# A change to a kernel

A Trainium2 kernel in Tile. Each change is traced through the code before it is run; then its result is given, and at the end why.

## The inputs

From the reference program:

~~~python
D_MODEL = 1024
BATCH = 1
SEQ = 1024
DEPTH = 1
MEM_LEN = 256
EPS = 1e-6
NEG_INF = -1e30
CONV_DIM = D_MODEL
CONV_KERNEL = 31
SSD_INNER = 2 * D_MODEL
SSD_HEAD_DIM = 64
SSD_HEADS = SSD_INNER // SSD_HEAD_DIM
SSD_GROUPS = 4
SSD_STATE = 128
SSD_CONV = 4
SSD_CHUNK = 128
SSD_XBC = SSD_INNER + 2 * SSD_GROUPS * SSD_STATE
ATTN_HEADS = 16
ATTN_KV_HEADS = 4
ATTN_HEAD_DIM = 64
ATTN_DIM = ATTN_HEADS * ATTN_HEAD_DIM
ATTN_KV_DIM = ATTN_KV_HEADS * ATTN_HEAD_DIM
ATTN_WINDOW = 128
ATTN_BLOCK = 128
REL_BUCKETS = 32
REL_MAX_DIST = 128
XATTN_HEADS = 4
XATTN_HEAD_DIM = D_MODEL // XATTN_HEADS
N_BRANCH = 3
MLP_HIDDEN = 4 * D_MODEL
OFF_CONV = 0
OFF_Z = OFF_CONV + 2 * CONV_DIM
OFF_XBC = OFF_Z + SSD_INNER
OFF_DT = OFF_XBC + SSD_XBC
OFF_Q = OFF_DT + SSD_HEADS
OFF_K = OFF_Q + ATTN_DIM
OFF_V = OFF_K + ATTN_KV_DIM
OFF_GATE = OFF_V + ATTN_KV_DIM
IN_COLS = OFF_GATE + N_BRANCH * D_MODEL
kernel_name = "hybrid_conv_ssd_swa_gated_trunk"
~~~

The reference program's inputs, by name, type and shape:

~~~text
x: float32 [1, 1024, 1024]
mem: float32 [1, 256, 1024]
rel_table: float32 [32, 16]
norm_mix: float32 [1, 1024]
w_in: float32 [1, 1024, 11808]
gate_bias: float32 [1, 3, 1024]
conv_dw_w: float32 [1, 31, 1024]
conv_dw_b: float32 [1, 1024]
conv_ln_g: float32 [1, 1024]
conv_ln_b: float32 [1, 1024]
w_conv_out: float32 [1, 1024, 1024]
ssd_conv_w: float32 [1, 4, 3072]
ssd_conv_b: float32 [1, 3072]
ssd_dt_bias: float32 [1, 32]
ssd_A_log: float32 [1, 32]
ssd_D: float32 [1, 32]
ssd_norm_g: float32 [1, 2048]
w_ssd_out: float32 [1, 2048, 1024]
attn_q_norm: float32 [1, 64]
attn_k_norm: float32 [1, 64]
attn_sinks: float32 [1, 16]
w_attn_out: float32 [1, 1024, 1024]
w_mix_out: float32 [1, 1024, 1024]
norm_xattn: float32 [1, 1024]
norm_mem: float32 [1, 1024]
w_xq: float32 [1, 1024, 1024]
w_xkv: float32 [1, 1024, 2048]
xattn_q_norm: float32 [1, 256]
xattn_k_norm: float32 [1, 256]
w_xo: float32 [1, 1024, 1024]
norm_mlp: float32 [1, 1024]
w_mlp_up: float32 [1, 1024, 4096]
w_mlp_down: float32 [1, 4096, 1024]
~~~

## The kernel

This version passes the check below. Parts that the changes do not touch are left out, as marked.

~~~python
import math
from contextlib import ExitStack
import numpy as np
import concourse.bass as bass
import concourse.tile as tile
from concourse import mybir
F32 = mybir.dt.float32
F32R = mybir.dt.float32r
AF = mybir.ActivationFunctionType
ALU = mybir.AluOpType
AX = mybir.AxisListType
PSUM = bass.MemoryType.PSUM
DRAM = bass.MemoryType.DRAM
P = 128
D = 1024
KT = D // P
T = 1024
NT = T // P
M = 256
EPS = 1e-6
NEG = -1e30
NTAP = 31
HPG = 8
# ... lines 24 to 42 left out
def trunk_kernel(tc, w_io):
# ... lines 44 to 46 left out
    with ctx:
        cpool = ctx.enter_context(tc.tile_pool(name="consts", bufs=1))
        wst = ctx.enter_context(tc.tile_pool(name="wstage", bufs=2))
        wp = ctx.enter_context(tc.tile_pool(name="wsplit", bufs=3))
        pg = ctx.enter_context(tc.tile_pool(name="pg", bufs=2, space=PSUM))
        pss = ctx.enter_context(tc.tile_pool(name="pss", bufs=4, space=PSUM))
        dram = ctx.enter_context(tc.tile_pool(name="scratch", bufs=1, space=DRAM))
        class Ordered:
            on = False
            def matmul(self, *a, **k):
                ins = nc.tensor.matmul(*a, **k)
                return tc.keep_in_program_order(ins) if self.on else ins
            def transpose(self, *a, **k):
                ins = nc.tensor.transpose(*a, **k)
# ... lines 61 to 66 left out
        def after(n, fn):
            side.append((steps_done[0] + n, fn))
        def step():
            steps_done[0] += 1
            owed[0] += pace[0]
            if owed[0] >= 1:
                owed[0] -= 1
                next(taps[0], 0)
            for i, (due, fn) in enumerate(side):
                if due <= steps_done[0]:
                    side.pop(i)
                    fn()
                    break
# ... lines 80 to 89 left out
        def C(name, i=0, n=1):
            o, w = _C[name]
            assert i + n <= w
            return cst[:, o + i:o + i + n]
# ... lines 94 to 107 left out
        d_h = dram.tile([8, P, T], F32, name="d_h")
# ... lines 109 to 111 left out
        def wslot(src, first=False, pool_=None, stage=None, tags=("wh", "wl")):
            with ExitStack() as e:
                if not first:
                    e.enter_context(tc.high_priority())
                st = (stage or wst).tile([P, 1024], F32, tag="ws", name="ws", bufs=2 if stage else None)
                if isinstance(src, list):
                    for n, part in enumerate(src):
                        nc.sync.dma_start(
                            st.rearrange("p (k n c) -> p k n c", k=2, n=2)[:, :, n, :],
                            part.rearrange("p (k c) -> p k c", c=256),
                        )
                else:
                    nc.sync.dma_start(st, src)
                wh = (pool_ or wp).tile([P, 1024], F32R, tag=tags[0], name="wh")
                wl = (pool_ or wp).tile([P, 1024], F32R, tag=tags[1], name="wl")
                act.copy(wh, st)
                pool.tensor_sub(wl, st, wh.bitcast(F32))
            return wh, wl
        def wpair(srcs, pool_):
            with tc.high_priority():
                wh = pool_.tile([P, 4, 512], F32R, tag="wh", name="wh2")
                wl = pool_.tile([P, 4, 512], F32R, tag="wl", name="wl2")
                for i, src in enumerate(srcs):
                    c = slice(i * 256, i * 256 + 256)
                    st = wst.tile([P, 1024], F32, tag="ws", name="ws")
# ... lines 137 to 141 left out
        def gemm_steps(slots, xh, xl, nk, pss_):
            for k in range(nk):
                wh, wl = slots(k)
                n = 0
                for stat, movs in ((wh, (xh, xl)), (wl, (xh,))):
                    for mv in movs:
                        for h in range(2):
                            sl = slice(h * 512, h * 512 + 512)
# ... lines 150 to 163 left out
        def ch_slots(src, first=False):
            wh, wl = wslot(src, first)
            return lambda k: (wh[:, k * P:(k + 1) * P], wl[:, k * P:(k + 1) * P])
        def gemm_tm(pss_, xh, xl, tts, slots, n):
            for k in range(KT):
                wh, wl = slots(k)
# ... lines 170 to 181 left out
        def tm_slots(src):
            pair = [wslot(src[i]) for i in range(2)]
            def at(k):
                wh, wl = pair[k // 4]
# ... lines 186 to 200 left out
        def token_rstd(pool_, acc, n, scale, eps, name):
            nt = n // P
            st = pss.tile([P, 512], F32, tag="s", name="ps_st")
            for t in range(nt):
                pe.matmul(st[:, t:t + 1], acc[:, t * P:(t + 1) * P], ones[:, 0:1], start=True, stop=True)
            return rsqrt_small(pool_, st[:, :nt], nt, scale, eps, name)
        def spread(pool_, r, n, name, out, dg=None):
            if dg is None:
                dg = pool_.tile([P, n], F32, tag=name + "_dg", name=name + "_dg")
            nt = n // P
            dve.tensor_mul(
                dg.rearrange("p (a b) -> p a b", b=P), ident.unsqueeze(1).to_broadcast([P, nt, P]),
                r.unsqueeze(2).to_broadcast([P, nt, P]),
            )
            for o in range(0, n, 512):
                po = pss.tile([P, 512], F32, tag="s", name="ps_bs")
                pe.matmul(po, ones, dg[:, o:o + 512], start=True, stop=True)
                act.copy(out[:, o:o + 512], po)
# ... lines 219 to 223 left out
        with ExitStack() as s1:
# ... lines 225 to 275 left out
            with ExitStack() as sc:
                xp = sc.enter_context(tc.tile_pool(name="xin", bufs=1))
                x2 = sc.enter_context(tc.tile_pool(name="xin2", bufs=2))
# ... lines 279 to 282 left out
                for k in range(KT):
# ... lines 284 to 293 left out
                    else:
                        sq = x2.tile([P, T], F32, tag="xsq", name="xsq")
# ... lines 296 to 303 left out
                for k in range(KT):
# ... lines 305 to 310 left out
                    else:
                        sq = x2.tile([P, M], F32, tag="msq", name="msq")
# ... lines 313 to 318 left out
                fps.append([pss.tile([P, 512], F32, tag="s", name="ps_s") for h in range(2)])
                for k in range(KT):
                    if k == KT - 1:
                        rx = token_rstd(xp, xacc, T, 1.0 / D, EPS, "xn")
                    for i in range(NRAW):
                        wh, wl = first[i](k)
                        for h in range(2):
                            sl = slice(h * 512, h * 512 + 512)
# ... lines 327 to 364 left out
                wk = sc.enter_context(tc.tile_pool(name="wkv", bufs=1))
                after(3, normalise)
                after(26, raw_gates)
                for s in range(4):
                    ps = pg.tile([P, T], F32, tag="g", name="ps_kv").rearrange("p (a b) -> p a b", b=512)
                    for kp in range(4):
                        wh, wl = wslot(
                            [w_io["w_xkv"][s * 2 + n, kp // 2][:, kp % 2 * 512:kp % 2 * 512 + 512] for n in range(2)],
                            pool_=wk if (s * 4 + kp) % 4 == 0 else None, stage=wk if kp % 2 else None,
# ... lines 374 to 419 left out
            taps[0] = convolve(taps_open.enter_context(tc.tile_pool(name="taps", bufs=1, side="right")))
            with ExitStack() as sc:
                w5 = sc.enter_context(tc.tile_pool(name="w512", bufs=3))
                tk = sc.enter_context(tc.tile_pool(name="tokens", bufs=2))
                def tm512(src, s, done):
                    ws = [wpair([src[s * 2 + i, h] for i in range(2)], w5) for h in range(2)]
                    for t2 in range(NT // 2):
                        ps = pg.tile([P, T], F32, tag="g", name="ps_tm").rearrange("p (a b) -> p a b", b=512)
                        for j in range(2):
                            tt = slice((t2 * 2 + j) * P, (t2 * 2 + j + 1) * P)
                            for k in range(KT):
                                wh, wl = (w[:, k % 4, :] for w in ws[k // 4])
                                pe.matmul(ps[:, j, :], uh[:, k, tt], wh, start=k == 0, stop=False)
                                pe.matmul(ps[:, j, :], uh[:, k, tt], wl, start=False, stop=False)
                                pe.matmul(ps[:, j, :], ul[:, k, tt], wh, start=False, stop=k == KT - 1)
                                if k % 2:
                                    step()
                        done(t2, ps)
                def heads_norm(tok, n):
                    sq = tk.tile([P, 2, n * 64], F32, tag="qsq", name="qsq", bufs=1)
                    act.activation(sq, tok, AF.Square)
                    ss = tk.tile([P, 2 * n], F32, tag=f"qss{n}", name="qss")
                    t4 = lambda ap: ap.rearrange("p a (h d) -> p (a h) d", d=64)
                    dve.tensor_reduce(ss, t4(sq), AX.X, ALU.add)
                    r = rsqrt_small(tk, ss, 2 * n, 1.0 / 64, EPS, f"qr{n}")
                    dve.tensor_mul(t4(tok), t4(tok), r.unsqueeze(2).to_broadcast([P, 2 * n, 64]))
                def to_channels(tok, n, dst, gcol, then):
# ... lines 447 to 457 left out
                    for j2 in range(n // 2):
                        after(TURN + j2, lambda j2=j2: piece(j2))
                def keys_values(t2, ps):
                    v = tk.tile([P, 2, 256], F32, tag="c4k", name="vtok")
                    act.copy(v, ps[:, :, 256:])
                    nc.sync.dma_start(d_v[t2 * 2:t2 * 2 + 2].rearrange("a p c -> p a c"), v)
# ... lines 464 to 467 left out
                    def dst():
                        kc.append(tk.tile([P, 2, 256], F32, tag="c4k", name="kch"))
                        return kc[0].rearrange("p j (a t) -> p j a t", a=2)
                    def store():
                        nc.sync.dma_start(d_k[:, :, t2 * 256:t2 * 256 + 256].rearrange("j p t -> p j t"), kc[0])
                    to_channels(tok, 2, dst, C("k_g"), store)
                qg8 = tk.tile([P, 1], F32, name="qg8", bufs=1)
                dve.tensor_scalar(qg8, C("q_g"), 0.125, None, ALU.mult)
                def queries_of(half):
                    def done(t2, ps):
# ... lines 478 to 481 left out
                        def dst():
                            if not qc:
                                qc.append(tk.tile([P, 2, 4, P], F32, tag="c4k", name="qch"))
                            return qc[0].rearrange("p a j t -> p j a t")
                        def store():
                            for a in range(2):
                                nc.sync.dma_start(d_q[t2 * 2 + a][:, half * 4:half * 4 + 4, :], qc[0][:, a, :, :])
                        to_channels(tok, 4, dst, qg8, store)
                    return done
                def z_of(g):
                    def done(t2, ps):
                        th = tk.tile([P, 2, 512], F32, tag="t4k", name="zth", bufs=3)
                        act.activation(th, ps, AF.Tanh, scale=0.5)
                        dve.scalar_tensor_tensor(th, th, 1.0, ps, ALU.add, ALU.mult)
                        nc.sync.dma_start(d_z[g * 4 + t2], th.rearrange("p a b -> p (a b)"))
# ... lines 497 to 501 left out
                nc.sync.dma_start(tb[:, 1, :], w_io["w_dt"])
# ... lines 503 to 506 left out
                def steps():
                    pdt = pg.tile([P, T], F32, tag="g", name="ps_dt")[:64]
                    for k in range(KT):
                        for mv in (UH, UL):
                            for h in range(2):
                                sl = slice(h * 512, h * 512 + 512)
                                pe.matmul(
                                    pdt[:, sl], tr[:, k, :], mv(k)[:, sl], start=k == 0 and mv is UH,
                                    stop=k == KT - 1 and mv is UL,
                                )
                        step()
                    dtT = tk.tile([P, T], F32, tag="t4k", name="dt_T", bufs=3)[:64]
                    act.copy(dtT, pdt)
                    after(4, lambda: softplus(dtT))
                def softplus(dtT):
# ... lines 522 to 531 left out
                    dve.tensor_add(v3, pd.rearrange("p (c h) -> p c h", h=32), row(C("dt_b", 0, 32)))
                    dve.tensor_scalar(z, v, -1.0, None, ALU.mult)
# ... lines 534 to 537 left out
                    dve.tensor_scalar(s, s, -1.0, None, ALU.mult)
# ... lines 539 to 544 left out
                    dve.tensor_scalar(z, q, 1.0 / (2 * NTERM + 1), 1.0 / (2 * NTERM - 1), ALU.mult, ALU.add)
# ... lines 546 to 550 left out
                    dve.scalar_tensor_tensor(dts, z, 2.0, v, ALU.mult, ALU.add)
                    aa = tb[:, 3, :32]
                    act.activation(aa, C("a_log", 0, 32), AF.Exp)
                    dve.scalar_tensor_tensor(
                        e.rearrange("p (c h) -> p c h", h=32), dts.rearrange("p (c h) -> p c h", h=32), -1.0,
                        row(aa), ALU.mult, ALU.mult,
                    )
                    after(32, sums)
                def sums():
# ... lines 560 to 563 left out
                    after(8, decays)
# ... lines 565 to 579 left out
                nc.sync.dma_start(rel, w_io["rel"])
# ... lines 581 to 591 left out
                after(8, distances)
                pace[0] = 0.6
                glu(1)
                tm512(w_io["w_kv"], 0, keys_values)
                glu(2)
                tm512(w_io["w_q"], 0, queries_of(0))
                glu(3)
                tm512(w_io["w_q"], 1, queries_of(1))
                glu(4)
                tm512(w_io["w_z"], 0, z_of(0))
                steps()
                glu(5)
                tm512(w_io["w_z"], 1, z_of(1))
                glu(6)
                tm512(w_io["w_z"], 2, z_of(2))
                glu(7)
                tm512(w_io["w_z"], 3, z_of(3))
                drain()
            with ExitStack() as sc:
                fs = sc.enter_context(ExitStack())
                ys = sc.enter_context(ExitStack())
                sp = ys.enter_context(tc.tile_pool(name="ssd", bufs=1, side="right"))
                fp = fs.enter_context(tc.tile_pool(name="fill", bufs=2))
# ... lines 615 to 621 left out
                def conv4(ct, out=None):
                    ps = gemm_ch(ch_slots(w_io["w_ch"][16 + ct]), UH, UL, KT, T)
# ... lines 624 to 626 left out
                    act.activation(a, v, AF.Identity, bias=C("c4_b", ct), scale=C("c4_w", ct * 4 + 3))
                    for s in range(1, 4):
                        dve.scalar_tensor_tensor(
                            a[:, s:], v[:, :T - s], C("c4_w", ct * 4 + 3 - s), a[:, s:], ALU.mult, ALU.add
# ... lines 631 to 633 left out
                    dve.scalar_tensor_tensor(out, v, 1.0, a, ALU.add, ALU.mult)
                    return out
                def to_tok(src, dst, behind=None):
# ... lines 637 to 641 left out
                    for o in range(2):
                        after(TURN_TOK + o, lambda o=o: piece(o))
                def cb_of(ctt, o):
                    pcb = pss.tile([P, 512], F32, tag="s", name="ps_cb")
                    for i in range(4):
                        tk = slice((o * 4 + i) * P, (o * 4 + i + 1) * P)
# ... lines 648 to 652 left out
                def core(g, ctt):
# ... lines 654 to 666 left out
                    def prepare(c):
                        hs = slice(c * 32 + g * HPG, c * 32 + (g + 1) * HPG)
# ... lines 669 to 671 left out
                        dve.tensor_mul(h3(xd), h3(xtok[:, c, :]), hb(dts[:, hs]))
                        xe = None
                        if c < NT - 1:
                            xe = fp.tile([P, GCOL], F32, tag="xe", name="xe")
                            pool.tensor_mul(h3(xe), h3(xtok[:, c, :]), hb(dtd[:, hs]))
                        pool.tensor_mul(h3(xtok[:, c, :]), h3(xtok[:, c, :]), hb(C("d_skip", g * HPG, HPG)))
# ... lines 678 to 683 left out
                def run(g, ctt, ops, exps, prepare):
# ... lines 685 to 687 left out
                    for c in range(NT):
                        fill(3)
                        hs = slice(c * 32 + g * HPG, c * 32 + (g + 1) * HPG)
# ... lines 691 to 693 left out
                        if c:
                            if c < NT - 1:
                                dec = fp.tile([P, GCOL], F32, tag="dec", name="dec", bufs=1)
                                pool.tensor_mul(h3(dec), h3(state), hb(cdec[:, hs]))
# ... lines 698 to 713 left out
                        if c:
                            yo = fp.tile([P, GCOL], F32, tag="yo", name="yo", bufs=1)
                            dve.tensor_mul(h3(yo), h3(pyo), hb(ecs[:, hs]))
# ... lines 717 to 721 left out
                def finish(g):
                    s1_ = sp.tile([P, NT], F32, tag="yss1", name="yss1")
                    for t2 in range(NT // 2):
                        zt = sp.tile([P, T], F32, tag="zt", name="zt", bufs=2).rearrange("p (a b) -> p a b", b=512)
                        nc.sync.dma_start(zt, d_z[g * 4 + t2].rearrange("p (a b) -> p a b", b=512))
                        y = xtok[:, t2 * 2:t2 * 2 + 2, :]
                        dve.tensor_mul(y, y, zt)
                        for j in range(2):
                            t = t2 * 2 + j
                            junk = sp.tile([P, GCOL], F32, tag="yjunk", name="yjunk")
                            act.activation(junk, y[:, j, :], AF.Square, accum_out=s1_[:, t:t + 1])
                    r = rsqrt_small(sp, s1_, NT, 1.0 / GCOL, 4 * EPS, "yr")
                    for tt in range(NT):
                        dve.tensor_scalar(xtok[:, tt, :], xtok[:, tt, :], r[:, tt:tt + 1], None, ALU.mult)
                    yts = {}
                    def piece(j, o):
# ... lines 738 to 741 left out
                        act.activation(yts[j][:, o * 512:(o + 1) * 512], ps, AF.Copy, scale=C("norm_g", g * 4 + j))
                        turned_y.append((g * 4 + j, o))
                        if o:
                            nc.sync.dma_start(d_yb[g * 4 + j], yts[j])
                    for j in range(4):
                        for o in range(2):
                            after(TURN_Y + j * (4 if g < 3 else 2) + o, lambda j=j, o=o: piece(j, o))
# ... lines 749 to 751 left out
                def turn_b(ctt):
                    to_tok(bt, btok)
                    for o in range(2):
                        after(TURN_TOK + o, lambda o=o: cb_of(ctt, o))
# ... lines 756 to 758 left out
                for g in range(4):
# ... lines 760 to 765 left out
                    for c in range(2):
                        after(2 + 4 * c, lambda c=c: do.exps(c))
# ... lines 768 to 778 left out
                ap_ = sc.enter_context(tc.tile_pool(name="attn", bufs=1))
                nsink = ap_.tile([P, 16], F32, name="nsink")
                dve.tensor_scalar(nsink, C("sinks", 0, 16), -1.0, None, ALU.mult)
# ... lines 782 to 803 left out
                at = sc.enter_context(tc.tile_pool(name="attn2", bufs=2))
                def scores(n, half):
# ... lines 806 to 811 left out
                    for p2 in range(2):
                        if p2:
                            yield
                        banks = [pss.tile([P, 512], F32, tag="s", name="ps_lg") for j in range(2)]
                        for q in range(2):
                            pr = p2 * 2 + q
                            for j in range(2):
                                kv = slice(j * 64, j * 64 + 64)
                                pe.matmul(
                                    banks[j][:, q * 256:q * 256 + kn], qn[n][kv, half * 4 + pr, :],
# ... lines 822 to 833 left out
                    sk = slice(half * 8, half * 8 + 8)
                    dve.scalar_tensor_tensor(nm, mx, -1.0, nsink[:, sk], ALU.mult, ALU.min)
# ... lines 836 to 848 left out
                    lgs.append(lg)
                    yield
                def turned(n, half, lg):
                    pTs = {}
                    pTl.append(pTs)
                    for b in range(1 if n == 0 else 0, 2):
                        for j in range(2):
                            pt = pss.tile([P, 512], F32, tag="s", name="ps_pt")
                            transposes(pt, [lg[:, pr * 2 + j, b * P:(b + 1) * P] for pr in range(4)])
                            pTs[b, j] = at.tile([P, 512], F32, tag="pT", name="pT", bufs=8)
                            act.copy(pTs[b, j], pt)
                        yield
# ... lines 861 to 877 left out
                for o in order[:2]:
                    for _ in scores(*o):
                        fill(1)
                fill(4)
                for i, o in enumerate(order):
                    pieces = [turned(*o, lgs[i]), scores(*order[i + 2]) if i + 2 < len(order) else iter(())]
                    for _ in range(2):
# ... lines 885 to 892 left out
        opa = ctx.enter_context(tc.tile_pool(name="opa", bufs=4))
        opb = ctx.enter_context(tc.tile_pool(name="opb", bufs=4))
        hp = ctx.enter_context(tc.tile_pool(name="h", bufs=1))
        ht = [hp.tile([P, T], F32, name=f"ht{i}") for i in range(KT)]
        def pair(pool_):
            return (
                pool_.tile([P, T], F32R, tag="oh", name="oh"), pool_.tile([P, T], F32R, tag="ol", name="ol"),
            )
        def split(pool_, src, scale=None):
            a, b = pair(pool_)
            if scale is None:
                act.copy(a, src)
                dve.tensor_sub(b, src, a.bitcast(F32))
            else:
                act.activation(a, src, AF.Copy, scale=scale)
                dve.scalar_tensor_tensor(b, src, scale, a.bitcast(F32), ALU.mult, ALU.subtract)
            return a, b
# ... lines 910 to 913 left out
        with ExitStack() as sc:
            mp = sc.enter_context(tc.tile_pool(name="merge", bufs=1))
            tp = sc.enter_context(tc.tile_pool(name="mtmp", bufs=2))
            merged = ht
            def load_split(srcs):
                out = []
                for k, s in enumerate(srcs):
                    if k % 3 < 2:
                        y = gp.tile([P, T], F32, tag="glu", name="yin")
                    else:
                        y = tp.tile([P, T], F32, tag="yin", name="yin", bufs=1)
                    nc.sync.dma_start(y, s)
                    out.append(split(opa if k < 4 else opb, y))
                return out
            def branch(parts, wsrc, gate0, first, between=None):
# ... lines 929 to 936 left out
                for i in range(KT):
# ... lines 938 to 943 left out
                    th = tp.tile([P, T], F32, tag="gth", name="gth")
                    nc.sync.dma_start(th, d_th[gate0 + i])
                    if first:
                        dve.scalar_tensor_tensor(merged[i], th, 1.0, ps, ALU.add, ALU.mult)
                    else:
                        dve.scalar_tensor_tensor(th, th, 1.0, ps, ALU.add, ALU.mult)
                        dve.tensor_add(merged[i], merged[i], th)
            branch(load_split([d_yb[i] for i in range(8)]), w_io["w_b0"], 8, True)
            yconv = mp.tile([P, KT, T], F32, name="yconv")
            acc = mp.tile([P, T], F32, name="ln_acc")
            for ct in range(8):
                nc.sync.dma_start(yconv[:, ct, :], d_cv[ct])
                if ct == 1:
                    pool.tensor_add(acc, yconv[:, 0, :], yconv[:, 1, :])
                elif ct > 1:
                    pool.tensor_add(acc, acc, yconv[:, ct, :])
            branch(load_split([d_yb[8 + i] for i in range(8)]), w_io["w_b1"], 8, False)
            onesd = mp.tile([P, P], F32, name="ones_d")
            dve.tensor_scalar(onesd, ones, 1.0 / D, None, ALU.mult)
            mean = mp.tile([P, T], F32, name="ln_mean")
            pr = mp.tile([P, T], F32, name="ln_r")
            def norm_step(i):
                if i == 1:
                    for h in range(2):
                        pm = pss.tile([P, 512], F32, tag="s", name="ps_mean")
                        pe.matmul(pm, onesd, acc[:, h * 512:h * 512 + 512], start=True, stop=True)
                        act.copy(mean[:, h * 512:h * 512 + 512], pm)
                    def centred(ct):
                        y = yconv[:, ct, :]
                        dve.tensor_sub(y, y, mean)
                        if ct == 0:
                            act.activation(acc, y, AF.Square)
                        else:
                            sq = tp.tile([P, T], F32, tag="lnsq", name="lnsq")
                            act.activation(sq, y, AF.Square)
                            pool.tensor_add(acc, acc, sq)
                    for ct in range(8):
                        after(2 + 3 * ct, lambda ct=ct: centred(ct))
                elif i == 5:
                    r = token_rstd(mp, acc, T, 1.0 / D, EPS, "ln")
                    after(4, lambda: spread(mp, r, T, "ln", pr, mean))
                    def scaled(ct):
                        y = yconv[:, ct, :]
                        dve.scalar_tensor_tensor(y, y, C("ln_g", ct), pr, ALU.mult, ALU.mult)
                        th = tp.tile([P, T], F32, tag="lnsq", name="lnth")
                        act.activation(th, y, AF.Tanh, bias=C("ln_b", ct), scale=0.5)
                        act.activation(y, y, AF.Identity, bias=C("ln_b", ct), scale=0.5)
                        dve.scalar_tensor_tensor(y, th, 1.0, y, ALU.add, ALU.mult)
                    for ct in range(8):
                        after(6 + 2 * ct, lambda ct=ct: scaled(ct))
            branch(load_split([d_yc[i] for i in range(8)]), w_io["w_c"], 16, False, norm_step)
            drain()
            parts = [split(opa if ct < 4 else opb, yconv[:, ct, :]) for ct in range(8)]
            branch(parts, w_io["w_a"], 0, False)
        gs.close()
        opc = ctx.enter_context(tc.tile_pool(name="opc", bufs=4))
        xr = ctx.enter_context(tc.tile_pool(name="xr", bufs=1))
        with tc.tile_pool(name="mix", bufs=2) as tp:
            parts = [split(opa if i < 4 else opb, ht[i], 0.5) for i in range(KT)]
            u2 = []
            acc = xr.tile([P, T], F32, tag="acc", name="h_acc")
            def squares(i):
                if i == 0:
                    act.activation(acc, ht[i], AF.Square)
                else:
                    sq = tp.tile([P, T], F32, tag="sq", name="h_sq")
                    act.activation(sq, ht[i], AF.Square)
                    pool.tensor_add(acc, acc, sq)
            for i in range(KT):
                ps = gemm_ch(ch_slots(w_io["w_mix"][i]), hi(parts), lo(parts), KT, T)
                xin = tp.tile([P, T], F32, tag="xin", name="xin")
                nc.sync.dma_start(xin, w_io["xT"][i])
                dve.tensor_add(ht[i], xin, ps)
                if i < 4:
                    u2.append(split(opc, ht[i], C("g_x", i)))
                squares(i)
            for i in range(4, KT):
                u2.append(split(opa, ht[i], C("g_x", i)))
        with ExitStack() as sc:
            qp = sc.enter_context(tc.tile_pool(name="xq", bufs=1))
            q2 = sc.enter_context(tc.tile_pool(name="xq2", bufs=2))
            rx, rx2 = [], []
            def factors():
                rx.append(token_rstd(xr, acc, T, 1.0 / D, EPS, "hx"))
                rx2.append(xr.tile([P, NT], F32, name="rx2"))
                dve.tensor_mul(rx2[0], rx[0], rx[0])
            after(2, factors)
            xg = qp.tile([P, 2], F32, name="xg")
            dve.tensor_scalar(xg, C("xq_g", 0, 2), 1.0 / 16, None, ALU.mult)
            def queries(h, inner=False):
                slots = tm_slots(w_io["w_xq"][h])
                qT = q2.tile([P, 2, T], F32, tag="xqT", name="xqT")
                if h == 0:
                    quads = [pg.tile([P, T], F32, tag="g", name="ps_tm").rearrange("p (a b) -> p a b", b=256) for o in range(2)]
                    for t0 in range(2):
                        tts = range(t0, NT, 2)
                        gemm_tm([quads[t // 4][:, t % 4, :] for t in tts], hi(u2), lo(u2), tts, slots, 256)
                for o in range(2):
                    ps = tm_quad(hi(u2), lo(u2), o, slots) if h else quads[o]
# ... lines 1043 to 1045 left out
                    for i in range(4):
                        junk = qp.tile([P, 256], F32, tag="xjunk", name="xjunk")
                        act.activation(junk, tok[:, i, :], AF.Square, accum_out=ss[:, i:i + 1])
                    rx_ = slice(o * 4, o * 4 + 4)
                    dve.tensor_mul(ss, ss, rx2[0][:, rx_])
                    r = rsqrt_small(q2, ss, 4, 1.0 / 256, EPS, "xr")
                    dve.tensor_mul(r, r, rx[0][:, rx_])
# ... lines 1053 to 1057 left out
                    for d in range(2):
                        after(TURN_XQ + d, lambda d=d, turn=turn: turn(d))
                return qT
            def attend(h, qT, outs, start):
# ... lines 1062 to 1069 left out
                def scores(t2):
                    ps = pss.tile([P, 512], F32, tag="s", name="ps_xl")
                    for j in range(2):
                        tt = t2 * 2 + j
# ... lines 1074 to 1078 left out
                    pr2 = slice(t2 * 2, t2 * 2 + 2)
# ... lines 1080 to 1083 left out
                    pps[t2] = pp
                    for j in range(2):
                        tt = t2 * 2 + j
# ... lines 1087 to 1092 left out
                def turn(t2):
                    if t2 % 2 == 0:
                        pTs[t2 // 2] = qp.tile([P, 2, 512], F32, tag="xpT", name="xpT")
                    pp = pps.pop(t2)
                    pt = pss.tile([P, 512], F32, tag="s", name="ps_xpt")
                    transposes(pt, [pp[:, j, b * P:(b + 1) * P] for b in range(2) for j in range(2)])
                    q_ = (t2 % 2) * 256
                    act.copy(pTs[t2 // 2][:, :, q_:q_ + 256], pt.rearrange("p (a b) -> p a b", b=256))
                def values(o, d):
                    po = pss.tile([P, 512], F32, tag="s", name="ps_xo")
                    for b in range(2):
                        pe.matmul(po, xv[:, b, d * P:d * P + P], pTs[o][:, b, :], start=b == 0, stop=b == 1)
                    a, b_ = outs[d]
                    sl = slice(o * 512, o * 512 + 512)
                    act.copy(a[:, sl], po)
                    dve.tensor_sub(b_[:, sl], po, a[:, sl].bitcast(F32))
                for at, fn, args in (
                    (0, scores, (0,)), (2, scores, (1,)), (5, turn, (0,)), (6, scores, (2,)), (7, turn, (1,)),
                    (8, scores, (3,)), (10, values, (0, 0)), (11, values, (0, 1)), (12, turn, (2,)), (13, turn, (3,)),
                    (15, values, (1, 0)), (16, values, (1, 1)),
                ):
                    after(start + at, lambda fn=fn, args=args: fn(*args))
            def project(parts, slot, i2, j):
                wh, wl = last_slot[0] = slot
                cols = lambda w, k: w[:, k * 256 + j * P:k * 256 + j * P + P]
                ps = gemm_ch(lambda k: (cols(wh, k), cols(wl, k)), hi(parts), lo(parts), 4, T)
                hv = ht[i2 * 2 + j]
                dve.tensor_add(hv, hv, ps)
            last_slot = [None]
            parts0 = [pair(opb) for _ in range(4)]
            qT = queries(0)
            qT1 = queries(1)
            attend(0, qT, parts0[:2], 0)
            qT = queries(2)
            attend(1, qT1, parts0[2:], 1)
            qT3 = queries(3)
            parts1 = [pair(opa) for _ in range(4)]
            attend(2, qT, parts1[:2], 2)
            attend(3, qT3, parts1[2:], 15)
            for i2 in range(4):
                project(parts0, wslot(w_io["w_xo"][0, i2]), i2, 0)
# ... lines 1134 to 1146 stand in the diff
        def slice_of(name, src):
            pool_, tag = next(spares)
            t = pool_.tile([P, 2, 512], F32R, tag=tag, name="blk")
# ... lines 1150 to 1196 stand in the diff
            dve.tensor_mul(q, q, q)
            rb = xr.tile([P, T], F32, tag="acc", name="rb")
            dg = opa.tile([P, T], F32, tag="ol", name="f_dg")
            f.append(rb)
# ... lines 1201 to 1207 stand in the diff
                nstat[0] += 1
                if n < 6:
                    t = wp.tile([P, 2, 512], F32R, tag=("wh", "wl")[n % 2], name="st")
                else:
                    t = opa.tile([P, 2, 512], F32R, tag="oh", name="st")
# ... lines 1213 to 1220 stand in the diff
                    for q in range(2):
                        w = (wst if q else mp).tile([P, 1024], F32, tag="ws", name="ws", bufs=2)
                        nc.sync.dma_start(w, w_io["w_up"][pr * 2 + q])
                        ws.append(w)
                    a11, a12, a21, a22 = ws[0][:, :512], ws[0][:, 512:], ws[1][:, :512], ws[1][:, 512:]
                    s1, s2, s3 = (mp.tile([P, 512], F32, tag="s", name="s", bufs=3) for _ in range(3))
                    dve.tensor_add(s1, a21, a22)
                    dve.tensor_sub(s2, s1, a11)
                    dve.tensor_sub(s3, a11, a21)
                    st = {}
                    srcs = {1: a11, 2: a12, 4: a22, 5: s1, 6: s2, 7: s3}
                    for j in order:
                        if j == 3:
                            dve.tensor_sub(s2, a12, s2)
                            st[j] = stationary(s2)
                        else:
                            st[j] = stationary(srcs[j])
                banks = {}
                names = {1: "x11", 2: "x21", 3: "x22", 4: "t4", 5: "t1", 6: "t2", 7: "t3"}
                ra, rb_ = (opa.tile([P, T], F32, tag="ol", name="r") for _ in range(2))
                p1 = mp.tile([P, 512], F32, tag="p1", name="p1", bufs=2)
                u2 = mp.tile([P, 512], F32, tag="u2", name="u2")
                u5 = mp.tile([P, 512], F32, tag="u5", name="u5")
                seen = set()
                def square(o):
                    dve.scalar_tensor_tensor(o, o, 0.0, o, ALU.max, ALU.mult)
                for j in order:
                    ps = banks[j] = pss.tile([P, 512], F32, tag="s", name="ps_up")
                    for k in range(4):
                        x = blocks[names[j]][k]
                        wh, wl = (st[j][:, h, k * P:(k + 1) * P] for h in range(2))
                        pe.matmul(ps, wh, x[:, 0, :], start=k == 0, stop=False)
                        pe.matmul(ps, wh, x[:, 1, :], start=False, stop=False)
                        pe.matmul(ps, wl, x[:, 0, :], start=False, stop=k == 3)
                        if k % 2:
                            step()
                    seen.add(j)
                    if j == 1:
                        act.copy(p1, ps)
                    if j in (1, 6) and {1, 6} <= seen:
                        dve.tensor_add(u2, p1, banks[6])
                    if j in (5, 6) and {5, 6} <= seen:
                        dve.tensor_add(u5, u2, banks[5])
                    if j == 7:
                        dve.tensor_add(u2, u2, ps)
                        o = rb_[:, 512:]
                        dve.tensor_add(o, u2, banks[5])
                        square(o)
                    if j == 2:
                        o = ra[:, :512]
                        dve.tensor_add(o, p1, ps)
                        square(o)
                    if j == 3:
                        o = ra[:, 512:]
                        dve.tensor_add(o, u5, ps)
                        square(o)
                        nc.sync.dma_start(d_r[pr * 2], ra)
                    if j == 4:
                        o = rb_[:, :512]
                        dve.tensor_add(o, u2, ps)
# ... lines 1281 to 1288 stand in the diff
                    if q < 2:
                        ps = pg.tile([P, T], F32, tag="g", name="ps_d")
                        outs.append([ps[:, :512], ps[:, 512:]])
                    else:
                        outs.append([pss.tile([P, 512], F32, tag="s", name="ps_d2") for h in range(2)])
                hs = []
                for blk in range(8):
                    slots = []
                    for i2 in range(2):
                        if blk % 2:
# ... lines 1299 to 1332 stand in the diff
def _tm(w):
    n = w.shape[1]
    return np.ascontiguousarray(w.reshape(2, 4, P, n // 256, 256).transpose(3, 0, 2, 1, 4)).reshape(n // 256, 2, P, 1024)
def _kb(w):
    k, n = w.shape
    return np.ascontiguousarray(w.reshape(k // 512, 4, P, n // 256, 256).transpose(0, 3, 2, 1, 4)).reshape(k // 512, n // 256, P, 1024)
def _cols(v):
    return np.ascontiguousarray(v.reshape(-1, P).T)
def _rows(v):
    return np.ascontiguousarray(np.broadcast_to(v.reshape(1, -1), (P, v.size)))
def _matrices():
    m = np.zeros((P, NMAT), np.float32)
    m[:, IDENT:IDENT + P] = np.eye(P)
    m[:, TRI:TRI + P] = np.triu(np.ones((P, P)))
    m[127, SEL:SEL + P] = 1
    m[:, ONES:ONES + P] = 1
    for i in range(P):
        dist = 127 - i
        if dist < 16:
            b = dist
        else:
            b = 16 + int(np.float32(np.log(np.float32(dist) / np.float32(16))) / np.float32(math.log(8.0)) * np.float32(16))
            b = min(b, 31)
        m[b, HOT + i] = 1
    return m
def pack(inputs):
    g = {k: np.asarray(v) for k, v in inputs.items()}
    w_in = g["w_in"][0]
    heads = lambda w, order: w.reshape(D, -1, 64)[:, order].reshape(D, -1)
    q = heads(w_in[:, 7200:8224], HEAD_ORDER)
    wc = g["w_attn_out"][0].reshape(16, 64, D)[HEAD_ORDER].reshape(D, D)
# ... lines 1364 to 1377 left out
    return {
# ... lines 1379 to 1389 left out
        "w_b0": _ch(g["w_ssd_out"][0][:D]),
        "w_b1": _ch(g["w_ssd_out"][0][D:]),
# ... lines 1392 to 1395 left out
        "w_xo": _kb(g["w_xo"][0]),
# ... lines 1397 to 1399 left out
def build(nc, packed):
    io = {k: nc.dram_tensor(k, v.shape, mybir.dt.from_np(v.dtype), kind="ExternalInput").ap() for k, v in packed.items()}
    io["outT"] = nc.dram_tensor("outT", (KT, P, T), F32, kind="ExternalOutput").ap()
    with tile.TileContext(nc) as tc:
        trunk_kernel(tc, io)
def kernel(**inputs):
# ... lines 1406 to 1411 left out
    out = r.results[0]["outT"]
    return np.ascontiguousarray(out.reshape(D, T).T).reshape(1, T, D)
~~~

## The check

Each version is built for the chip and then run in the instruction-level simulator with its race detector on. The run must end, and the outputs must be finite and agree with the reference within bounds. A version can fail by a data race, a semaphore race, a deadlock, NaN or inf, wrong values, a read of memory that it has not written, or a refusal by the build. The simulator fills memory that was never written with NaN and refuses most reads of bytes that still belong to an earlier tile. Tile gives a tile its slot at its first write; tiles of one tag take their slots in the order in which the code first writes them, while other ready work may be reordered; a deadlock over slots is found when the kernel is built.

## Change 1, to the kernel above

~~~diff
--- before.py
+++ after.py
@@ -1134,13 +1134,14 @@
                 project(parts0, last_slot[0], i2, 1)
             drain()
         def spare():
-            for pool_, tags, n in ((opc, ("oh", "ol"), 4), (opb, ("oh", "ol"), 4), (opd, ("sl",), 3)):
+            for pool_, tags, n in ((opc, ("oh", "ol"), 4), (opb, ("oh", "ol"), 4), (opd, ("sl",), 1)):
                 for tag in tags:
                     for _ in range(n):
                         yield pool_, tag
             for i in (0, 4, 1, 5, 2, 6, 3, 7):
                 yield hp, f"ht{i}"
-            yield opd, "sl"
+            for _ in range(3):
+                yield opd, "sl"
         opd = ctx.enter_context(tc.tile_pool(name="opd", bufs=4))
         spares = spare()
         blocks = {}
@@ -1150,47 +1151,9 @@
             act.copy(t[:, 0, :], src)
             dve.tensor_sub(t[:, 1, :], src, t[:, 0, :].bitcast(F32))
             blocks.setdefault(name, []).append(t)
-        acc = xr.tile([P, T], F32, tag="acc", name="h_acc3")
-        with tc.tile_pool(name="pre", bufs=2) as tp:
-            rbx = opd.tile([P, T], F32, tag="sl", name="rbx")
-            dg = tp.tile([P, T], F32, tag="sq", name="hx_dg", bufs=1)
-            after(0, lambda: spread(xr, rx[0], T, "hx", rbx, dg))
-            for kp in range(4):
-                if kp % 2 == 0:
-                    slots = [wslot(w_io["w_xo"][1, kp // 2 + 2 * q]) for q in range(2)]
-                vs = []
-                for q in range(2):
-                    i = kp + 4 * q
-                    project(parts1, slots[q], i // 2, kp % 2)
-                    nc.sync.dma_start(d_h[i], ht[i])
-                    v = tp.tile([P, T], F32, tag="v", name="v")
-                    dve.scalar_tensor_tensor(v, ht[i], C("g_mlp", i), rbx, ALU.mult, ALU.mult)
-                    vs.append(v)
-                    if i == 0:
-                        act.activation(acc, ht[i], AF.Square)
-                    else:
-                        sq = tp.tile([P, T], F32, tag="sq", name="sq", bufs=1)
-                        act.activation(sq, ht[i], AF.Square)
-                        pool.tensor_add(acc, acc, sq)
-                    lo_, hi_ = v[:, :512], v[:, 512:]
-                    if q == 0:
-                        slice_of("x11", lo_)
-                        t1 = tp.tile([P, 512], F32, tag="t1", name="t1", bufs=1)
-                        dve.tensor_sub(t1, hi_, lo_)
-                        slice_of("t1", t1)
-                t2, t3 = (tp.tile([P, 512], F32, tag="t", name="t") for _ in range(2))
-                b12, (b21, b22) = vs[0][:, 512:], (vs[1][:, :512], vs[1][:, 512:])
-                dve.tensor_sub(t2, b22, t1)
-                slice_of("t2", t2)
-                slice_of("x21", b21)
-                slice_of("x22", b22)
-                dve.tensor_sub(t3, b22, b12)
-                slice_of("t3", t3)
-                dve.tensor_sub(t2, b21, t2)
-                slice_of("t4", t2)
         f = []
         def factor():
-            r = token_rstd(xr, acc, T, 1.0 / D, EPS, "hm")
+            r = token_rstd(xr, sums[0], T, 1.0 / D, EPS, "hm")
             q = xr.tile([P, NT], F32, name="rq")
             dve.reciprocal(q, rx[0])
             dve.tensor_mul(q, q, r)
@@ -1201,7 +1164,37 @@
             after(4, lambda: spread(xr, q, T, "f", rb, dg))
         with ExitStack() as sc:
             mp = sc.enter_context(tc.tile_pool(name="up", bufs=1))
-            after(8, factor)
+            rbx = opd.tile([P, T], F32, tag="sl", name="rbx")
+            dg = opd.tile([P, T], F32, tag="sl", name="hx_dg")
+            after(0, lambda: spread(xr, rx[0], T, "hx", rbx, dg))
+            for kp in range(4):
+                if kp % 2 == 0:
+                    slots = [wslot(w_io["w_xo"][1, kp // 2 + 2 * q]) for q in range(2)]
+                vs = []
+                for q in range(2):
+                    i = kp + 4 * q
+                    project(parts1, slots[q], i // 2, kp % 2)
+                    nc.sync.dma_start(d_h[i], ht[i])
+                    v = opd.tile([P, T], F32, tag="sl", name="v")
+                    dve.scalar_tensor_tensor(v, ht[i], C("g_mlp", i), rbx, ALU.mult, ALU.mult)
+                    vs.append(v)
+                    lo_, hi_ = v[:, :512], v[:, 512:]
+                    if q == 0:
+                        slice_of("x11", lo_)
+                        t1 = mp.tile([P, 512], F32, tag="p1", name="t1", bufs=2)
+                        dve.tensor_sub(t1, hi_, lo_)
+                        slice_of("t1", t1)
+                t2 = mp.tile([P, 512], F32, tag="u2", name="t2")
+                t3 = mp.tile([P, 512], F32, tag="u5", name="t3")
+                b12, (b21, b22) = vs[0][:, 512:], (vs[1][:, :512], vs[1][:, 512:])
+                dve.tensor_sub(t2, b22, t1)
+                slice_of("t2", t2)
+                slice_of("x21", b21)
+                slice_of("x22", b22)
+                dve.tensor_sub(t3, b22, b12)
+                slice_of("t3", t3)
+                dve.tensor_sub(t2, b21, t2)
+                slice_of("t4", t2)
             nstat = [0]
             def stationary(src):
                 n = nstat[0] % 10
@@ -1213,8 +1206,23 @@
                 act.copy(t[:, 0, :], src)
                 pool.tensor_sub(t[:, 1, :], src, t[:, 0, :].bitcast(F32))
                 return t
+            def squares_of(i):
+                if i == 0:
+                    sums.append(xr.tile([P, T], F32, tag="acc", name="h_acc3"))
+                hq = opa.tile([P, T], F32, tag="ol", name="h_sq3")
+                nc.sync.dma_start(hq, d_h[i])
+                if i == 0:
+                    act.activation(sums[0], hq, AF.Square)
+                else:
+                    act.activation(hq, hq, AF.Square)
+                    pool.tensor_add(sums[0], sums[0], hq)
+            sums = []
             ORDER = (6, 1, 5, 7, 2, 3, 4)
             for pr in range(16):
+                if 2 <= pr < 10:
+                    squares_of(pr - 2)
+                elif pr == 11:
+                    after(0, factor)
                 order = ORDER if pr else (1, 5, 6, 2, 3, 7, 4)
                 with tc.high_priority():
                     ws = []
@@ -1281,8 +1289,7 @@
                         square(o)
                         nc.sync.dma_start(d_r[pr * 2 + 1], rb_)
             drain()
-        with ExitStack() as sc:
-            dp = sc.enter_context(tc.tile_pool(name="down", bufs=2))
+        if True:
             for hf in range(2):
                 outs = []
                 for q in range(4):
@@ -1299,34 +1306,43 @@
                             slots.append(wslot(w_io["w_down"][blk, hf * 2 + i2], pool_=opa, tags=("oh", "ol")))
                         else:
                             slots.append(wslot(w_io["w_down"][blk, hf * 2 + i2]))
-                    for k in range(4):
-                        n = blk * 4 + k
+                    ins = []
+                    def operand(n):
                         r = opc.tile([P, T], F32, tag="ol", name="r_in")
                         nc.sync.dma_start(r, d_r[n])
                         if 20 <= n < 24:
                             hs.append(opd.tile([P, T], F32, tag="sl", name="hv"))
                             nc.sync.dma_start(hs[-1], d_h[hf * 4 + n - 20])
-                        xh, xl = split(opb, r)
-                        for q in range(4):
-                            wh, wl = (w[:, k * 256 + q % 2 * P:k * 256 + q % 2 * P + P] for w in slots[q // 2])
-                            for h in range(2):
-                                sl = slice(h * 512, h * 512 + 512)
-                                pe.matmul(outs[q][h], wh, xh[:, sl], start=n == 0, stop=False)
-                                pe.matmul(outs[q][h], wh, xl[:, sl], start=False, stop=False)
-                                pe.matmul(outs[q][h], wl, xh[:, sl], start=False, stop=n == 31)
+                        ins.append(split(opb, r))
+                    def product(k, q, h):
+                        n = blk * 4 + k
+                        xh, xl = ins[k]
+                        wh, wl = (w[:, k * 256 + q % 2 * P:k * 256 + q % 2 * P + P] for w in slots[q // 2])
+                        sl = slice(h * 512, h * 512 + 512)
+                        pe.matmul(outs[q][h], wh, xh[:, sl], start=n == 0, stop=False)
+                        pe.matmul(outs[q][h], wh, xl[:, sl], start=False, stop=False)
+                        pe.matmul(outs[q][h], wl, xh[:, sl], start=False, stop=n == 31)
+                    if blk < 7:
+                        for k in range(4):
+                            operand(blk * 4 + k)
+                            for q in range(4):
+                                for h in range(2):
+                                    product(k, q, h)
+                                step()
+                        continue
+                    for k in range(4):
+                        operand(28 + k)
+                    for q in range(4):
+                        i = hf * 4 + q
+                        o = hp.tile([P, T], F32, tag=f"ht{i}", name="o")
+                        for h in range(2):
+                            sl = slice(h * 512, h * 512 + 512)
+                            for k in range(4):
+                                product(k, q, h)
                             step()
-                            if n == 31:
-                                i = hf * 4 + q
-                                o = dp.tile([P, T], F32, tag="o", name="o")
-                                for h in range(2):
-                                    sl = slice(h * 512, h * 512 + 512)
-                                    dve.tensor_mul(o[:, sl], outs[q][h], f[0][:, sl])
-                                    if hf:
-                                        dve.tensor_add(o[:, sl], o[:, sl], hs[q][:, sl])
-                                        nc.sync.dma_start(w_io["outT"][i][:, sl], o[:, sl])
-                                if not hf:
-                                    pool.tensor_add(o, o, hs[q])
-                                    nc.sync.dma_start(w_io["outT"][i], o)
+                            dve.tensor_mul(o[:, sl], outs[q][h], f[0][:, sl])
+                            dve.tensor_add(o[:, sl], o[:, sl], hs[q][:, sl])
+                            nc.sync.dma_start(w_io["outT"][i][:, sl], o[:, sl])
 def _ch(w):
     k, n = w.shape
     return np.ascontiguousarray(w.reshape(k // P, P, n // P, P).transpose(2, 1, 0, 3)).reshape(n // P, P, k)
~~~

### Trace

1. Hunks, in the diff's order.
 - `spare()`: the `opd`/`"sl"` entries go from 3 early and 1 late to 1 early and 3 late.
 - The "pre" block is removed, with its pool, `acc`, and the tags `v`, `sq`, `t1`, `t`. `factor` now reads `sums[0]`.
 - The block returns inside pool "up". `rbx`, `dg` and every `v` take `opd` tag `sl`; `t1` takes `mp` `p1`; `t2` takes `u2`; `t3` takes `u5`. `after(8, factor)` goes.
 - `squares_of` is added. It reads `d_h` into `opa` `ol`, sums into `xr` `acc`, and is called for pr 2..9. `factor` is queued at pr 11.
 - The pool "down" is gone.
 - The down loop is split into `operand` and `product`. Block 7 runs q-major, and `o` takes `hp` tags `ht{i}`.

2. Count of spares. Slices number 7 per `kp`, 28 in all. The generator yields 8 (`opc`) + 8 (`opb`) + 1 + 8 (`ht`) + 3 = 28, so `next(spares)` never runs out. Numbering from 0: 0..15 go to `opc`/`opb`, 16 to `sl`, 17..24 to ht0,4,1,5,2,6,3,7, and 25..27 to `sl`.

3. Do the `ht` slices overwrite live rows? `kp`=2 makes slices 14..20: x11, t1, t2(`sl`), x21(ht0), x22(ht4), t3(ht1), t4(ht5). Rows 0, 4, 1 and 5 were finished at `kp` 0 and 1. `kp`=3 makes 21 x11(ht2), 22 t1(ht6), 23 t2(ht3), 24 x21(ht7), then three `sl`. Slices 23 and 24 come after both `q` trips, so `project`, the `d_h` store and the `v` read of rows 3 and 7 precede them in code. The old square of `ht[i]` is gone, which only removes a reader.

4. The tight place: four `sl` slots, holding `rbx` throughout. `spread` is queued with `after(0, ...)` and runs at a step of the first `project`, before the first `v`. It writes `dg` first, then `rbx`.
 - dg=A, rbx=B, v(0,0)=C, v(0,1)=D.
 - v(1,0) takes A, because `dg` is last read by the matmuls of `spread`. v(1,1) takes C or D, both last read inside `kp`=0.
 - Say v(1,1)=C, v(2,0)=D, v(2,1)=A. Slice 16 (t2 of `kp`=2) needs a slot: v(1,1) is dead, so it takes C and keeps it through "up".
 - v(3,0) and v(3,1) take D and A once `kp`=2 has ended.
 - Slice 25 (x22 of `kp`=3): `rbx` had its last read in the `scalar_tensor_tensor` of v(3,1), so B is free.
 - Slice 26 (t3): does v(3,0) still have a reader? Its last is `dve.tensor_sub(t3, b22, b12)`, one line before. D is free.
 - Slice 27 (t4): v(3,1) is last read by `dve.tensor_sub(t2, b21, t2)`, just before `slice_of("t4", t2)`. A is free.
 Every claim waits only on instructions earlier in the code. Slots come from a free pool, not by a fixed turn, so `rbx` staying in B does not block v(1,1). No cycle follows.

5. Temporaries in `mp`. `t2` of `kp`+1 waits for the slice t4 of `kp`, and `t3` for slice t3; both are earlier. At pr 0 `u2` is first written at j=6, after slice t4 of `kp`=3 in code; that slice has its slot by step 4. `u5` and `p1` follow likewise. Shapes are [P, 512] F32 and the `bufs` values match those of the up loop, so the pool does not grow.

6. Weights of pr 0 under `high_priority`, now in the same pool as the `kp` loop. `stationary` takes `wp` `wh`/`wl` and `opa` `oh`. The tiles ahead in those tags are the `wslot` weights of `w_xo` and `parts1`, whose readers are the `project` matmuls. None of these depends on pr 0. An early load can only wait.

7. Names. `sums` also names the function queued by `after(32, sums)` inside `softplus`. Is that lookup late enough to find the list? `softplus` runs in the token phase, which ends with `drain()`, long before `sums = []`. `squares_of` appends at pr 2 and `factor` reads at pr 11, so `sums[0]` exists. The `dg` of `factor` is its own local, so the lambda for "hx" keeps the trunk one, and it runs at once.

8. Squares: `i` = pr − 2 covers 0..7. `hq` is loaded from `d_h[i]`, each row stored in the `kp` loop after `project`, so the bytes are written and Tile tracks the dependency. `i`=0 writes `sums[0]` whole; later trips square `hq` in place on ScalarE and add on GpSimd, all SBUF. Tag `acc` has one slot: `h_acc` was last read in `factors`, `h_acc3` is last read by `token_rstd` in `factor`, and `rb` is first written in `spread` 4 steps later. This order holds.

9. `opa` `ol`, four slots: the `parts1` lows, then `ra`, `rb_` per pr, `hq` at pr 2..9, and `f_dg` at pr 11. `ra`/`rb_` free after their `d_r` stores, `hq` after its add, or after the square at `i`=0. At most `hq`, `ra`, `rb_` and one older tile press at once, and waits go backward only.

10. PSUM at pr 11. `factor` runs at the first step, inside j=6; `st` takes one `pss` slot beside bank 6, while leftovers of pr 10 are freed by earlier adds. At the fourth step after, inside j=5, `spread` takes two slots. Banks 6 and 1 already have their readers in code (`p1` copy, `u2` add), and only bank 5 is open. Three slots of four suffice. PE waits on the DVE product into `f_dg`, which needs nothing later.

11. Down loop. For `blk` < 7 the matmul order per bank is as before. For `blk` 7, `operand(28+k)` fills four `opb` pairs; tags `oh` and `ol` have 4 slots each, freed by the products of block 6, earlier in code. `r_in` also has four. Each bank sums k=0..3 after blocks 0..6; `start` only at n=0, `stop` at n=31 on the last term. With 4 + 4 banks each accumulator owns one, so no second group's start clears it; the Trainium skill's PSUM page says the start flag clears the bits of the whole bank.

12. Does DVE read a bank PE is writing? `outs[q][0]` is read while PE fills `outs[q][1]`: halves of a 4 KiB tile, 2 KiB each, hence different banks. The PSUM page allows engines on different banks at once, and Tile serialises same-bank pairs. The `hf`=1 starts wait for the tiles' last DVE reads.

13. Output. `o` uses `ht{i}` with i = 0..7, once each; earlier holders are slices last read in "up". Both halves are written before their store. `hs[q]` is loaded at n = 20..23, one per q, in `sl` after the slices die; `hf`=1 reuses them after the adds of `hf`=0. `f[0]` is appended in `factor` and filled by `spread` during pr 11. `outs[q][h]` is the one PSUM input of the multiply, as the PSUM page requires for VectorE.

14. Weighing. No count, name or order fails. The riskiest new access is slice 27 claiming the slot of v(3,1) while slices 16, 25 and 26 hold the other three; `dve.tensor_sub(t2, b21, t2)` ahead of `slice_of("t4", t2)` closes it. What remains is the exact slot handling of the builder. The forecast is that the version passes.

Verdict before the run: it passes the check (chance of passing: 83 in 100).

### Result

The version passed the check.

## Why change 1 passed

A near version deadlocked:

~~~text
DeadlockException: Deadlock detected!
Tile blk_14842 (needed by I-14843, InstTensorCopy from kernel.py::1150) is waiting for a slot of tag 'sl' of pool 'opd' (bufs=4); all of that tag's slots are held by blk_14836, blk_14839, rbx_14562, v_14831.
Tile ws_15373 (needed by I-15374, InstDMACopy from kernel.py::1230) is waiting for a slot of tag 'ws' (without tag= or offset=, a tile's tag is its name) of pool 'up' (bufs=2); all of that tag's slots are held by ws_15081, ws_15227.
Tile st_15103 (needed by I-15104, InstTensorCopy from kernel.py::1205) is waiting for a slot of tag 'wl' of pool 'wsplit' (bufs=3); all of that tag's slots are held by st_14952, st_14958, st_14965.
[cut]
~~~

From that version to this one:

~~~diff
--- before.py
+++ after.py
@@ -1135,5 +1135,5 @@
             drain()
         def spare():
-            for pool_, tags, n in ((opc, ("oh", "ol"), 4), (opb, ("oh", "ol"), 4), (opd, ("sl",), 3)):
+            for pool_, tags, n in ((opc, ("oh", "ol"), 4), (opb, ("oh", "ol"), 4), (opd, ("sl",), 1)):
                 for tag in tags:
                     for _ in range(n):
@@ -1141,5 +1141,6 @@
             for i in (0, 4, 1, 5, 2, 6, 3, 7):
                 yield hp, f"ht{i}"
-            yield opd, "sl"
+            for _ in range(3):
+                yield opd, "sl"
         opd = ctx.enter_context(tc.tile_pool(name="opd", bufs=4))
         spares = spare()
~~~

It holds because at each claim on `opd` tag `sl` at least one of its four slots can be freed without the claimant. The easiest place to break was `kp`=2, where `rbx` is still needed by `kp`=3 and `v` of both trips is live. Here `(opd, ("sl",), 1)` gives only the t2 slice an `sl` slot; x21, x22, t3 and t4 go to `ht0`, `ht4`, `ht1`, `ht5`. The other three slices wait for `for _ in range(3):`, which falls on x22, t3 and t4 of `kp`=3. By then the last read of `rbx` and, in turn, of each `v` comes earlier in the code.

The near version drew three early `sl` entries, so t2, x21 and x22 of `kp`=2 all needed `sl`. Its message fits: the waiting `blk_14842` is likely x22, the two held `blk` tiles t2 and x21, and `v_14831` likely the second `v`, which x22 itself copies from. `rbx_14562` is needed by the next `kp`. The first `v` is absent from the list, likely because the t3 subtraction was scheduled ahead. The `ws` and `st` waits likely follow from this. The rule, from the message and the code: a slot frees only after its tile's last access, here its last reader. The build found the deadlock, so no program resulted.

The trace in hindsight. Step 4 decided it, with step 2's count of 28 spares, 8 + 8 + 1 + 8 + 3, and step 3's mapping. Recounted, `kp`=2 is slices 14 to 20 with slice 16 in `sl`, and slices 25 to 27 take the slots of `rbx`, v(3,0) and v(3,1). Step 12's "halves of a 4 KiB tile" holds only for q below 2; for q of 2 and 3 the code takes two separate `pss` tiles, so its conclusion of different banks stands. Step 9's "At most `hq`, `ra`, `rb_` and one older tile" was asserted rather than counted. Step 14 left open "the exact slot handling of the builder"; the pass settles that for this build, and settles nothing about the chip. The trace named no second fault.

To carry over. When temporaries are moved into a tag that also hands out long-lived tiles, count at each claim the live temporaries plus the permanent holders against `bufs`. Check that some holder's last reader does not depend on the claim itself.
